# A change to a kernel

A Trainium2 kernel in Tile. Each change is traced through the code before it is run; then its result is given, and at the end why.

## The inputs

From the reference program:

~~~python
D_MODEL = 1024
BATCH = 1
SEQ = 1024
DEPTH = 1
HEAD_DIM = 64
DIL_GROUPS = ((128, 1), (512, 4), (2048, 16))
N_GROUPS = 3
HEADS_PER_GROUP = 4
N_ATTN_HEADS = N_GROUPS * HEADS_PER_GROUP
ATTN_W = N_ATTN_HEADS * HEAD_DIM
ATTN_OUT_W = HEADS_PER_GROUP * HEAD_DIM
BLK = 128
SGU_CHUNK = 128
SGU_GROUPS = 4
SGU_W = 512
SGU_GROUP_W = SGU_W // SGU_GROUPS
N_BRANCH = 2
IN_W = 3 * ATTN_W + 2 * SGU_W + N_BRANCH * D_MODEL
MEM_LEN = 256
MEM_HEADS = 4
MEM_HEAD_DIM = 128
MEM_W = MEM_HEADS * MEM_HEAD_DIM
D_FF = -(-8 * D_MODEL // (3 * 256)) * 256
EPS = 1e-6
kernel_name = "hybrid_dilated_attn_sgu_gated_block"
_drawn_inputs = setup_inputs
def setup_inputs(seed: int = 0) -> dict:
    key = jax.random.key(seed)
    ks = jax.random.split(key, 24)
    f32 = jnp.float32
    def nrm(k, shape, scale):
        return jax.random.normal(k, shape, f32) * scale
    def gain(k, shape):
        return 1.0 + 0.02 * jax.random.normal(k, shape, f32)
    L = DEPTH
    return {
        "x": nrm(ks[0], (BATCH, SEQ, D_MODEL), 1.0),
        "mem": nrm(ks[1], (BATCH, MEM_LEN, D_MODEL), 1.0),
        "g_mix": gain(ks[2], (L, D_MODEL)),
        "w_in": nrm(ks[3], (L, D_MODEL, IN_W), D_MODEL ** -0.5),
        "b_gate": nrm(ks[4], (L, N_BRANCH * D_MODEL), 0.1),
        "w_sgu_spatial": nrm(ks[5], (L, SGU_GROUPS, SGU_CHUNK, SGU_CHUNK), 0.5 * SGU_CHUNK ** -0.5),
        "b_sgu_spatial": 1.0 + nrm(ks[6], (L, SGU_GROUPS, SGU_CHUNK), 0.1),
        "g_sgu": gain(ks[7], (L, SGU_W)),
        "w_branch_attn": nrm(ks[8], (L, ATTN_OUT_W, D_MODEL), ATTN_OUT_W ** -0.5),
        "w_branch_sgu": nrm(ks[9], (L, SGU_W, D_MODEL), SGU_W ** -0.5),
        "w_out": nrm(ks[10], (L, D_MODEL, D_MODEL), D_MODEL ** -0.5),
        "g_cross": gain(ks[11], (L, D_MODEL)),
        "g_mem": gain(ks[12], (L, D_MODEL)),
        "w_q_cross": nrm(ks[13], (L, D_MODEL, MEM_W), D_MODEL ** -0.5),
        "w_kv_cross": nrm(ks[14], (L, D_MODEL, 2 * MEM_W), D_MODEL ** -0.5),
        "w_o_cross": nrm(ks[15], (L, MEM_W, D_MODEL), MEM_W ** -0.5),
        "g_ffn": gain(ks[16], (L, D_MODEL)),
        "w_gate_up": nrm(ks[17], (L, D_MODEL, 2 * D_FF), D_MODEL ** -0.5),
        "w_down": nrm(ks[18], (L, D_FF, D_MODEL), D_FF ** -0.5),
        "g_final": gain(ks[19], (D_MODEL,)),
    }
def setup_inputs(seed=0):
    import zlib
    import numpy as np
    out = dict(_drawn_inputs(seed))
    spreads = {}
    factors = {'g_mix': 5.16,
     'b_gate': 3.449,
     'g_sgu': 8.0,
     'g_cross': 8.0,
     'g_mem': 8.0,
     'g_ffn': 11.137,
     'g_final': 8.031}
    for name, (base, spread) in spreads.items():
        noise = np.random.default_rng([zlib.crc32(name.encode()), seed]).standard_normal(out[name].shape)
        drawn = base * np.exp(spread * noise) if base else spread * noise
        out[name] = __import__('jax').numpy.asarray(drawn.astype(out[name].dtype))
    for name, factor in factors.items():
        out[name] = (out[name] * factor).astype(out[name].dtype)
    return out
~~~

## The kernel

This version passes the check below. Parts that the changes do not touch are left out, as marked.

~~~python
# ... lines 1 to 4 stand in the diff
from concourse.masks import make_identity
from concourse._compat import with_exitstack
F32 = mybir.dt.float32
F32R = mybir.dt.float32r
I32 = mybir.dt.int32
AF = mybir.ActivationFunctionType
ALU = mybir.AluOpType
PSUM = bass.MemoryType.PSUM
P = 128
D = 1024
S = 1024
NK = D // P
NT = S // P
HALF = 512
HD = 64
GROUPS = 3
HPG = 4
ATTN_W = 768
SGU_W = 512
MEM = 256
MH = 4
MEM_W = 512
FF = 2816
NJ = FF // P
EPS = 1e-6
MASKED = 1e30
class Order:
    def __init__(self, limit):
        self.now = 0.0
        self.limit = limit
        self.live = []
        self.waiting = []
    def spawn(self, gen, delay=0.0, key=None):
        self.waiting.append([self.now + delay, gen, key])
    def _advance(self, th):
        try:
            cost, lat = next(th[1])
            self.now += cost
            th[0] = self.now + lat
        except StopIteration:
            self.live.remove(th)
    def _chains(self):
        while True:
            while self.waiting and len(self.live) < self.limit:
                self.live.append(self.waiting.pop(0))
            for th in self.live:
                if th[0] <= self.now:
                    self._advance(th)
                    break
            else:
                return
    def run(self, main):
        for cost, _ in main:
            self.now += cost
            self._chains()
        self.join()
    def busy(self, key=None):
        return any(key is None or th[2] == key for th in self.live + self.waiting)
    def join(self, key=None):
        while self.busy(key):
            self._chains()
            if self.live:
                self.now = max(self.now, min(th[0] for th in self.live))
@with_exitstack
def tile_hybrid_dilated_attn_sgu_gated_block(
    ctx: ExitStack,
    tc: tile.TileContext,
    x: bass.AP,
    mem: bass.AP,
    g_mix: bass.AP,
    w_in: bass.AP,
    b_gate: bass.AP,
    w_sgu_spatial: bass.AP,
    b_sgu_spatial: bass.AP,
    g_sgu: bass.AP,
    w_branch_attn: bass.AP,
    w_branch_sgu: bass.AP,
    w_out: bass.AP,
    g_cross: bass.AP,
    g_mem: bass.AP,
# ... lines 85 to 93 left out
):
# ... lines 95 to 112 left out
    def split(src, hi, lo, pin=False, eng=None):
        i = nc.scalar.activation(hi, src, AF.Copy)
# ... lines 115 to 189 left out
    def turn(hn, g, dst):
        for kk in range(4):
# ... lines 192 to 198 left out
            for k2 in range(2):
                gc = colc[:, g + 2 * kk + k2:g + 2 * kk + k2 + 1]
                p = ps[:, k2 * 256:(k2 + 1) * 256]
                nc.scalar.activation(hi[:, k2], p, AF.Copy, scale=gc)
# ... lines 203 to 210 left out
    order = Order(4)
# ... lines 212 to 220 left out
    def next_w(ahead=2):
        while plan and len(ready_w) < 1 + ahead:
# ... lines 223 to 234 left out
    QK_PAIRS = [(g, pr) for g in range(GROUPS) for pr in range(2)]
    GATES = D // P
    for g in range(GROUPS):
# ... lines 238 to 246 left out
    plan_w(*[chunk256(w_branch_sgu, jj * 256, 0) for jj in range(4)])
# ... lines 248 to 319 left out
    def wino(out, plain_first=False):
# ... lines 321 to 324 left out
        nc.scalar.activation(p1, a, AF.Copy)
# ... lines 326 to 387 left out
    def wino_rows(out):
# ... lines 389 to 397 left out
        for i in range(2):
            nc.scalar.activation(p1[i], a[i], AF.Copy)
# ... lines 400 to 439 left out
    qk_d = dram.tile([GROUPS, 2, 2, P, S], F32, name="qk_d")
    v_d = dram.tile([GROUPS, S, 256], F32, name="v_d")
# ... lines 442 to 463 left out
    def start():
# ... lines 465 to 470 left out
            ss = small.tile([P, 8], F32, name="ss", tag="ss")
            nc.scalar.activation(hn, xs[b], AF.Square, accum_out=ss[:, 0:1])
            r = neg_rsqrt(ss[:, 0:1], 1)
            def scale():
                for n in range(2):
                    ns = slice(n * 512, (n + 1) * 512)
                    nc.vector.scalar_tensor_tensor(hn[:, ns], xs[b][:, ns], r[:, 0:1], gb[n],
                                                   op0=ALU.mult, op1=ALU.mult)
                return hn
            return scale
        def turn_x(hn, b):
            half, t = divmod(b, 4)
            for q in range(2):
                ps = PS("psT")
                for k in range(4):
                    nc.tensor.transpose(ps[:, k * P:(k + 1) * P], hn[:, (4 * q + k) * P:(4 * q + k + 1) * P], ident)
                hi, lo = [fc[QUARTERS[half][q]][hl][:, :, t * P:(t + 1) * P] for hl in range(2)]
                split(ps.rearrange("p (k t) -> p k t", k=4), hi, lo)
        def first(b, ps):
            for n, (al, wl) in enumerate(((0, 0), (1, 0), (0, 1))):
                for k in range(NK):
                    nc.tensor.matmul(ps, lhsT=a_k(0, al, k)[:, b * P:(b + 1) * P], rhs=ws[k // 4][wl][:, k % 4],
                                     start=n == 0 and k == 0, stop=n == 2 and k == NK - 1)
        def warm(n):
            ps = PS("warm")
            for _ in range(n):
                nc.tensor.transpose(ps[:, :P], ident, ident)
        with tc.manual_schedule():
            grow = W("grow"), W("grow")
            for n in range(2):
                nc.scalar.dma_start(grow[n][:1, :], g_mix[:, n * 512:(n + 1) * 512])
            w = []
            for b in range(3):
                load_x(b)
                w.append(start_w())
            load_x(3, 4, 5)
            minus = W("minus")
            nc.vector.memset(minus[:1, :P], -1.0)
            gb = [PS("gb") for _ in range(2)]
            warm(18)
            for n in range(2):
                nc.tensor.matmul(gb[n], lhsT=minus[:1, :P], rhs=grow[n][:1, :], start=True, stop=True)
            warm(10)
            hn = {0: norm_x(0)()}
            ws = [next(w[0])]
            scale1 = norm_x(1)
            ws.append(next(w[1]))
            turn_x(hn.pop(0), 0)
            hn[1] = scale1()
            w.append(start_w())
            load_x(6, 7)
            ws.append(next(w[2]))
            vs = [[H("v") for _ in range(2)] for g in range(2)]
            for b in range(0, NT, 2):
                for c in range(4):
                    g, i = divmod(c, 2)
                    if b and b + 2 < NT and c < 2:
                        hn[b + 2 + i] = norm_x(b + 2 + i)()
                    if i == 0:
                        ps = PS("psv")
                    pi = ps[:, i * 256:(i + 1) * 256]
                    if b == 0 and g == 0:
                        first(i, pi)
                        if i == 0:
                            turn_x(hn.pop(1), 1)
                            hn[2] = norm_x(2)()
                            ws.append(next(w[3]))
                        else:
                            hn[3] = norm_x(3)()
                    else:
                        yield from token_major(ws[2 * g:2 * g + 2], b + i, pi)
                    if b + 2 < NT and c >= 2:
                        turn_x(hn.pop(b + 2 + i), b + 2 + i)
                    if i == 1:
                        o = vs[g][b // 4][:, (b % 4) * 256:(b % 4 + 2) * 256]
                        if g == 0:
                            nc.scalar.activation(o, ps, AF.Copy)
                        else:
                            nc.vector.tensor_copy(o, ps)
        turn_rows(load_rows(ROWS, nc.gpsimd), 52, slice(0, 20), slice(28, 52))
# ... lines 551 to 557 stand in the diff
    def proj_v(g):
        w = [next_w(0), next_w(0)]
        for b4 in range(2):
            t = H("v")
            for b2 in range(2):
                ps = PS("psv")
                for i in range(2):
                    yield from token_major(w, 4 * b4 + 2 * b2 + i, ps[:, i * 256:(i + 1) * 256])
                nc.scalar.activation(t[:, b2 * 512:(b2 + 1) * 512], ps, AF.Copy)
            store_v(g, b4, t)
    class QK:
        def __init__(self, g, pr):
            self.g, self.pr = g, pr
            self.t = [H("q"), H("k")]
        def add(self, which, half, x_, y_):
            g = self.g
            nc.vector.tensor_add(qk_view(g, self.t[which], half * HALF, HALF), by_dil(g, x_), by_dil(g, y_))
        def q(self, half, src):
            g = self.g
            nc.scalar.activation(qk_view(g, self.t[0], half * HALF, HALF), by_dil(g, src), AF.Copy, scale=QSCALE)
        def store(self, which):
            nc.sync.dma_start(qk_d[self.g, self.pr, which], self.t[which])
        def c11(self, a):
            self.q(0, a)
        def c22(self, v, b):
            self.add(1, 1, v, b)
        def c12(self, u, c):
            self.add(1, 0, u, c)
            self.store(1)
        def c21(self, p1, b):
            nc.vector.tensor_add(p1, p1, b)
            self.q(1, p1)
            self.store(0)
    class Act:
        def __init__(self, func, dst, bias_=(None, None)):
            self.func, self.dst, self.bias = func, dst, bias_
            self.t = [H("act") for _ in range(2)]
        def put(self, which, half, src):
            kw = {} if self.bias[which] is None else {"bias": self.bias[which]}
            nc.scalar.activation(self.t[which][:, half * HALF:(half + 1) * HALF], src, self.func, **kw)
        def add(self, which, half, x_, y_):
            nc.vector.tensor_add(x_, x_, y_)
            self.put(which, half, x_)
        def c11(self, a):
            self.put(0, 0, a)
        def c22(self, v, b):
            self.add(1, 1, v, b)
        def c12(self, u, c):
            self.add(1, 0, u, c)
            nc.scalar.dma_start(self.dst[1], self.t[1])
        def c21(self, p1, b):
            self.add(0, 1, p1, b)
            nc.scalar.dma_start(self.dst[0], self.t[0])
    def gate_bias(which, j):
        return colc[:, which * 8 + j:which * 8 + j + 1]
    def load_qk(g, pr):
        qk[g, pr] = [H("q"), H("k")]
        for which in range(2):
            nc.gpsimd.dma_start(qk[g, pr][which], qk_d[g, pr, which])
        if pr == 0:
            d = DIL[g]
            vts[g] = [H("v") for _ in range(2)]
            src = v_d[g].rearrange("(b i r) c -> i r b c", r=d, i=P)
            for t in range(2):
                o = vts[g][t].rearrange("p (n c) -> p n c", c=256)
                if d == 1:
                    nc.gpsimd.dma_start(o, src[:, 0, 4 * t:4 * t + 4])
                elif d == 4:
                    for r in range(2):
                        nc.gpsimd.dma_start(o[:, 2 * r:2 * r + 2], src[:, 2 * t + r])
                else:
                    nc.gpsimd.dma_start(o, src[:, 4 * t:4 * t + 4, 0])
    def units(g):
        if g == 0:
            return [[(0, (0,))]] + [[(b, (b - 1, b))] for b in range(1, 8)]
        if g == 1:
            its = []
            for r in (0, 2):
                its.append([(2 * r, (2 * r,)), (2 * r + 2, (2 * r + 2,))])
                its.append([(2 * r + 1, (2 * r, 2 * r + 1))])
                its.append([(2 * r + 3, (2 * r + 2, 2 * r + 3))])
            return its
        return [[(b, (b,)), (b + 1, (b + 1,))] for b in range(0, 8, 2)]
    def attn_it(g, pr, it, st):
        if (g, pr) not in oT:
            oT[g, pr] = H("oT")
        q, k = qk[g, pr]
        vt = vts[g]
        T = W("T")
        lay = []
        c = 0
        cost = 0.0
        for hh in range(2):
            S_hd = PS("psS")
            cs = c
            for (b, kbs) in it:
                n = len(kbs) * P
                S_ps = S_hd[:, c - cs:c - cs + n]
                nc.tensor.matmul(S_ps, lhsT=q[hh * HD:(hh + 1) * HD, b * P:(b + 1) * P],
                                 rhs=k[hh * HD:(hh + 1) * HD, kbs[0] * P:kbs[0] * P + n], start=True, stop=True)
                lay.append((b, kbs, hh, c, n, S_ps))
                c += n
                cost += n / P * 0.216
        for (b, kbs, hh, c0, n, S_ps) in lay:
            h = 2 * pr + hh
            col = (g * HPG + h) * 8 + b
            bt = bias[g][:, h * P:(h + 1) * P] if g == 2 else bias[g][:, h * 256 + 256 - n:(h + 1) * 256]
            nc.vector.tensor_tensor_reduce(T[:, c0:c0 + n], S_ps, bt, op0=ALU.add, op1=ALU.min,
                                           scale=1.0, scalar=3e38, accum_out=nmx[:, col:col + 1])
            nc.scalar.activation(T[:, c0:c0 + n], T[:, c0:c0 + n], AF.Exp, bias=nmx[:, col:col + 1], scale=-1.0,
                                 accum_out=den[:, col:col + 1])
        yield cost, 3.0
        E_ps = PS("psE")
# ... lines 671 to 676 stand in the diff
        else:
            nc.vector.tensor_copy(ET[:, :c], E_ps[:, :c])
        yield c / P * 0.107, 1.8
        for (b, kbs, hh, c0, n, _) in sorted(lay, key=lambda l: l[0]):
            q4, ob = divmod(b, 4)
            if q4 not in st:
                st[q4] = [PS("psO"), 0]
            O = st[q4][0]
            for j, kb in enumerate(kbs):
                v = vt[kb // 4][:, (kb % 4) * 256 + (2 * pr + hh) * HD:(kb % 4) * 256 + (2 * pr + hh + 1) * HD]
                nc.tensor.matmul(O[hh * HD:(hh + 1) * HD, ob * P:(ob + 1) * P], lhsT=v,
                                 rhs=ET[:, c0 + j * P:c0 + (j + 1) * P],
                                 start=(j == 0), stop=(j == len(kbs) - 1))
            st[q4][1] += 1
            if st[q4][1] == 8:
                d = DIL[g]
                nr = max(1, d // 2)
                o = oT[g, pr].rearrange("p (i r) -> p r i", r=d)
                if d == 1:
# ... lines 696 to 702 stand in the diff
        def add(i):
            if i < len(its):
                load_qk(*its[i])
            yield 0.0, 0.0
        for i, (g, pr) in enumerate(its):
            st = {"n": 0}
            for n, it in enumerate(units(g)):
                order.spawn(attn_it(g, pr, it, st), delay=2.0, key="attn%d" % g)
                if n == 4:
                    order.spawn(add(i + 2), key="load")
            if pr == 1:
                order.spawn(stats(g), key="stats")
        order.spawn(combine(), key="combine")
    vt_s = []
    def sv(tb, c0=0, n=512):
        return vt_s[tb // 4][:, tb % 4, c0:c0 + n]
    ssv = const.tile([P, 16], F32, name="ssv")
    rsv = const.tile([P, 8], F32, name="rsv")
    class SV:
        def put(self, ch, half, src):
            t = H("sv")
            for b2 in range(2):
                o = t[:, b2 * 512:(b2 + 1) * 512]
                nc.scalar.activation(o, src[b2], AF.Gelu_apprx_tanh)
                for i in range(2):
                    tb = 4 * half + 2 * b2 + i
                    nc.scalar.activation(src[b2][:, i * 256:(i + 1) * 256], o[:, i * 256:(i + 1) * 256], AF.Square,
                                         accum_out=ssv[:, ch * 8 + tb:ch * 8 + tb + 1])
            nc.scalar.dma_start(sv_d[4 * half:4 * half + 4, :, ch * 256:(ch + 1) * 256].rearrange("b i c -> i b c"),
                              t.rearrange("p (b c) -> p b c", c=256))
        def add(self, ch, half, x_, y_):
            for a, b in zip(x_, y_):
                nc.vector.tensor_add(a, a, b)
            self.put(ch, half, x_)
        def c11(self, a):
            self.put(0, 0, a)
        def c22(self, v, b):
            self.add(1, 1, v, b)
        def c12(self, u, c):
            self.add(1, 0, u, c)
        def c21(self, p1, b):
            self.add(0, 1, p1, b)
            nc.vector.tensor_add(ssv[:, :8], ssv[:, :8], ssv[:, 8:])
            nc.vector.tensor_copy(rsv, rsqrt(ssv[:, :8], 8, SGU_W))
    def sgu_start():
        ws_f = W("wsf")
        nc.sync.dma_start(ws_f.rearrange("p (g s) -> p g s", g=4), w_sgu_spatial[0].rearrange("g t s -> t g s"))
        for g in range(4):
            nc.gpsimd.affine_select(ws_f[:, g * P:(g + 1) * P], ws_f[:, g * P:(g + 1) * P], pattern=[[-1, P]],
                                    compare_op=ALU.is_ge, fill=0.0, base=0, channel_multiplier=1)
        sguc = H("sguc")
        consts_["sguc"] = sguc
        nc.sync.dma_start(sguc[:, 512:1024], bass.AP(tensor=b_sgu_spatial.tensor, offset=b_sgu_spatial.offset,
                                                     ap=[[0, P], [1, 512]]))
        yield 0.0, 4.0
        ps = PS("pst")
        for g in range(4):
            nc.tensor.transpose(ps[:, g * P:(g + 1) * P], ws_f[:, g * P:(g + 1) * P], ident)
        nc.vector.tensor_copy(sguc[:, :512], ps)
        yield 0.43, 0.0
    def sgu_load():
        for half in range(2):
            nc.gpsimd.dma_start(vt_s[half], sv_d[4 * half:4 * half + 4].rearrange("b i c -> i b c"))
    def sgu_norm():
        for tb in range(NT):
            nc.vector.tensor_scalar(sv(tb), sv(tb), rsv[:, tb:tb + 1], None, op0=ALU.mult)
    yS, yA = [], []
    def spatial():
        sguc = consts_["sguc"]
        for g in range(4):
            t = BIG("yS", (P, 2, S))
            yh, yl = t[:, 0], t[:, 1]
            ut = H("u")
            nc.gpsimd.dma_start(ut, u_d[g])
            for half in range(2):
                ps = PS("psm")
                for i in range(4):
                    tb = half * 4 + i
                    nc.tensor.matmul(ps[:, i * P:(i + 1) * P], lhsT=sv(tb, g * P, P),
                                     rhs=sguc[:, g * P:(g + 1) * P], start=True, stop=True)
                m = W("m")
                bsb = sguc[:, 512 + g * P:512 + (g + 1) * P][:, None, :].to_broadcast([P, 4, P])
                nc.vector.scalar_tensor_tensor(m.rearrange("p (a t) -> p a t", a=4),
                                               ps.rearrange("p (a t) -> p a t", a=4), colc[:, 16 + g:17 + g], bsb,
                                               op0=ALU.mult, op1=ALU.add)
                hs = slice(half * HALF, (half + 1) * HALF)
                nc.vector.tensor_mul(m, m, ut[:, hs])
                split(m, yh[:, hs], yl[:, hs])
                yield 0.86, 0.0
            yS.append((yh, yl))
    sc_d = dram.tile([GROUPS, 2, HPG, S], F32, name="sc_d")
    wt_d = dram.tile([GROUPS, HPG, S], F32, name="wt_d")
# ... lines 795 to 802 stand in the diff
        stT = W("stT")
        for w_, t in enumerate((nmx, den)):
            nc.tensor.transpose(ps[:32, w_ * P:(w_ + 1) * P], t[:, g * 32:(g + 1) * 32], ident)
        nc.vector.tensor_copy(stT[:32, :256], ps[:32, :256])
        d = DIL[g]
        stat = W("stat")
        for w_ in range(2):
            q = nc.sync if g < 2 else (nc.scalar, nc.gpsimd)[w_]
            q.dma_start(sc_d[g, w_].rearrange("h (b q) -> (h b) q", q=P), stT[:32, w_ * P:(w_ + 1) * P])
            src = sc_d[g, w_].rearrange("h (r c i) -> h c r i", r=d, i=64 // d)
            for h in range(HPG):
                q.dma_start(
                    stat[h * 16:(h + 1) * 16, w_ * 64:(w_ + 1) * 64].rearrange("p (r i) -> p r i", r=d), src[h])
        yield 0.22, 0.0
        for w_ in range(2):
            nc.gpsimd.tensor_copy(comb(3 * w_ + g).rearrange("p (i r) -> p i r", r=d),
                                  stat[:64, w_ * 64:(w_ + 1) * 64].rearrange("p (r i) -> p i r", r=d))
    def combine():
        while order.busy("stats"):
            yield 0.0, 1.0
        low, tot = comb(6), comb(7)
        nc.vector.tensor_tensor(low, comb(0), comb(1), op=ALU.min)
        nc.vector.tensor_tensor(low, low, comb(2), op=ALU.min)
        for g in range(3):
            nc.vector.tensor_sub(comb(g), low, comb(g))
        n_, dn_ = [consts_["comb"][:64, i * 192:(i + 1) * 192] for i in range(2)]
        nc.scalar.activation(n_, n_, AF.Exp)
        nc.vector.tensor_mul(dn_, dn_, n_)
        nc.vector.tensor_add(tot, comb(3), comb(4))
        nc.vector.tensor_add(tot, tot, comb(5))
        nc.vector.reciprocal(low, tot)
        for g in range(3):
            nc.vector.tensor_mul(comb(g), comb(g), low)
            nc.scalar.dma_start(wt_d[g].rearrange("h (c i) -> (h c) i", i=64), comb(g))
        wbc = {}
        for pr in range(2):
            for g in range(3):
                t = wbc[g, pr] = H("wbc")
# ... lines 841 to 846 stand in the diff
            nc.vector.tensor_add(oT[0, pr], oT[0, pr], oT[1, pr])
            nc.vector.tensor_add(oT[0, pr], oT[0, pr], oT[2, pr])
            y = H("yAh", F32R), H("yAl", F32R)
            split(oT[0, pr], *y)
            yA.append(y)
            yield 0.0, 0.0
    mg = [[None] * 4 for _ in range(2)]
    def branch_sgu(jj):
        wb = next_w(1)
        t = big.tile([P, 2, 1024], F32, name="mg", tag="b")
        for j2 in range(2):
            nc.gpsimd.dma_start(t[:, :, j2 * 512:(j2 + 1) * 512],
                                sig_d[1, 2 * jj + j2].rearrange("p (h t) -> p h t", h=2))
        for half in range(2):
            mg[half][jj] = t[:, half]
            hs = slice(half * HALF, (half + 1) * HALF)
            for j2 in range(2):
                cs = slice(j2 * P, (j2 + 1) * P)
                ps = PS("psb")
                yield from mm3(ps, [(wb[0][:, i, cs], wb[1][:, i, cs], yS[i][0][:, hs], yS[i][1][:, hs])
                                    for i in range(4)], T512)
                m = mg[half][jj][:, j2 * 512:(j2 + 1) * 512]
                nc.vector.tensor_mul(m, m, ps)
    def branch_attn():
        wb = [next_w(1), next_w(0)]
        for half in range(2):
            hs = slice(half * HALF, (half + 1) * HALF)
            for jj in range(4):
                ga = H("sig")
                nc.gpsimd.dma_start(ga.rearrange("p (j t) -> p j t", j=2),
                                    sig_d[0, 2 * jj:2 * jj + 2, :, hs].rearrange("j p t -> p j t"))
                for j2 in range(2):
                    j = 2 * jj + j2
                    w, cs = wb[j // 4], slice((j % 4) * P, (j % 4 + 1) * P)
                    ps = PS("psa")
                    yield from mm3(ps, [(w[0][:, i, cs], w[1][:, i, cs], yA[i][0][:, hs], yA[i][1][:, hs])
                                        for i in range(2)], T512)
                    g = ga[:, j2 * 512:(j2 + 1) * 512]
                    nc.vector.tensor_mul(g, g, ps)
                nc.vector.tensor_add(mg[half][jj], mg[half][jj], ga)
    mem_ = {}
    def mem_norm():
        mt = [H("mem") for _ in range(2)]
        junk = H("junk")
        ss = small.tile([P, 8], F32, name="ss", tag="ss")
        for i in range(2):
            nc.sync.dma_start(mt[i], mem[0, i * P:(i + 1) * P, :])
            nc.scalar.activation(junk, mt[i], AF.Square, accum_out=ss[:, i:i + 1])
        r = neg_rsqrt(ss[:, :2], 2)
        for i in range(2):
            nc.vector.tensor_scalar(mt[i], mt[i], r[:, i:i + 1], None, op0=ALU.mult)
        yield 0.0, 11.0
        mT = [BIG(f"mT{hl}", (P, 8, MEM)) for hl in range(2)]
        mem_["mT"] = mT
        yield from turn(mt, G_MEM, lambda kk: tuple(mT[hl][:, 2 * kk:2 * kk + 2, :] for hl in range(2)))
    def mem_kv(step):
        if step == 0:
            order.join("mem")
            mem_["kT"] = [H("kTh", F32R), H("kTl", F32R)]
        if step == 2:
            mem_["vm"] = [H("vmh", F32R), H("vml", F32R)]
        mT, kT, vm = mem_["mT"], mem_["kT"], mem_.get("vm")
        if step < 2:
            for h in (2 * step, 2 * step + 1):
                w = next_w(1)
                ps = PS("psk")
                yield from mm3(ps[:, :MEM], [(w[0][:, k], w[1][:, k], mT[0][:, k], mT[1][:, k]) for k in range(NK)],
                               T256)
                split(ps[:, :MEM], kT[0][:, h * MEM:(h + 1) * MEM], kT[1][:, h * MEM:(h + 1) * MEM])
        else:
            ch = step - 2
            w = [next_w(1), next_w(1 if step == 2 else 0)]
            ps = PS("psv")
            for mb in range(2):
                yield from mm3(ps[:, mb * 256:(mb + 1) * 256],
                               [(mT[0][:, k, mb * P:(mb + 1) * P], mT[1][:, k, mb * P:(mb + 1) * P],
                                 w[k // 4][0][:, k % 4], w[k // 4][1][:, k % 4]) for k in range(NK)], T256)
            vv = [t.rearrange("p (m c) -> p m c", m=2)[:, :, ch * 256:(ch + 1) * 256] for t in vm]
            split(ps.rearrange("p (m c) -> p m c", m=2), vv[0], vv[1])
    h = []
# ... lines 927 to 941 left out
    def seven(kp, raw, weights, combine, done, tail, after=None, todo=()):
# ... lines 943 to 957 left out
        for s_ in range(7):
# ... lines 959 to 963 left out
            for block in [[k] for k in range(kp - t_)] + [list(range(kp - t_, kp))]:
                n0 = s_ * kp + block[0]
                while n_prep < min(n0 + 4, len(steps)):
# ... lines 967 to 985 left out
        while todo:
# ... lines 987 to 1007 left out
    def out_proj():
# ... lines 1009 to 1028 left out
        def after(s_, block):
            if block[-1] == 3 and s_ in (4, 6):
                for i in range(2):
                    order.spawn(norm_half(cT, int(s_ == 6), i, G_CROSS, "cT"),
# ... lines 1033 to 1039 left out
    def q_proj(half):
        order.join("c%d" % half)
# ... lines 1042 to 1098 left out
    def spawn_cross(half):
        for hp in range(2):
            st = {}
            for t4 in range(4):
                order.spawn(cross_it(half, hp, t4, st), delay=1.5, key="x%d" % half)
    wos = []
    def cross_out(half):
        order.join("x%d" % half)
# ... lines 1107 to 1109 left out
        for t4 in range(4):
# ... lines 1111 to 1127 left out
            if t4 % 2 == 1:
                order.spawn(norm_ff(half, t4 // 2), key="f%d" % half)
    raw_f, hm = {}, {}
    def norm_ff(half, i):
# ... lines 1132 to 1149 left out
        for kk in range(2):
            for c in range(2):
# ... lines 1152 to 1158 left out
                for k2 in range(2):
                    g = G_FFN + 4 * c + 2 * kk + k2
                    nc.scalar.activation(t[:, k2], ps[:, k2 * 256:(k2 + 1) * 256], AF.Copy, scale=colc[:, g:g + 1])
                split(t, *[fc_kk(names[c], hl, kk)[:, :, cs] for hl in range(2)])
                yield 0.43, 0.3
    def ff_plain(j):
        wg, wu = next_w(0), next_w(0)
        t = H("hmf")
        for half in range(2):
            order.join("f%d" % half)
# ... lines 1169 to 1214 left out
    def down():
# ... lines 1216 to 1244 left out
        def combine(s_, k):
            e, o = even[k], odd.get(k)
            if s_ == 0:
                nc.vector.tensor_sub(e[:, lo_], e[:, hi_], e[:, lo_])
            elif s_ == 2:
                nc.vector.tensor_add(o[:, lo_], o[:, lo_], e[:, lo_])
            elif s_ == 3:
                nc.vector.scalar_tensor_tensor(e[:, lo_], o[:, hi_], -1.0, e[:, lo_], op0=ALU.mult, op1=ALU.subtract)
        ys, ssq = {}, {}
        def square(tb, c):
            if c == 0 and tb % 2 == 0 and tb < 4 or c == 1 and tb % 2 == 0 and tb >= 4:
                ys[tb // 2] = big.tile([P, 2, D], F32, name="y", tag="b")
            if tb not in ssq:
                ssq[tb] = small.tile([P, 8], F32, name="ss", tag="ssf", bufs=4)
            y = ys[tb // 2][:, tb % 2]
            cs = slice(c * HALF, (c + 1) * HALF)
            nc.scalar.activation(y[:, cs], h[tb][:, cs], AF.Square, accum_out=ssq[tb][:, c:c + 1])
        def finish(tb):
            y = ys[tb // 2][:, tb % 2]
            ss = ssq[tb]
            nc.vector.tensor_add(ss[:, 4:5], ss[:, 0:1], ss[:, 1:2])
            r = neg_rsqrt(ss[:, 4:5], 1)
            for c in ((0, 1) if tb < 4 else (1, 0)):
                cs = slice(c * HALF, (c + 1) * HALF)
                if tb < 4:
                    nc.scalar.activation(y[:, cs], h[tb][:, cs], AF.Copy, scale=r[:, 0:1])
                    nc.gpsimd.tensor_mul(y[:, cs], y[:, cs], ng[:, cs])
                elif c == 1:
                    nc.scalar.activation(y[:, cs], y[:, cs], AF.Copy, scale=r[:, 0:1])
                else:
                    nc.vector.scalar_tensor_tensor(y[:, cs], h[tb][:, cs], r[:, 0:1], ng[:, cs],
                                                   op0=ALU.mult, op1=ALU.mult)
                if tb == NT - 1:
                    (nc.sync if c == 0 else nc.scalar).dma_start(out[0, tb * P:(tb + 1) * P, cs], y[:, cs])
            if tb < NT - 1:
                nc.sync.dma_start(out[0, tb * P:(tb + 1) * P, :], y)
        def done(s_, t, ps):
            u, l = t, 4 + t
            if s_ < 2:
                return [lambda: add_into(s_, t, ps)]
            add_into(s_, t, ps)
            if s_ == 4:
                return [lambda: square(u, 0), lambda: square(u, 1), lambda: finish(u)]
            if s_ == 5:
                def rest():
                    square(l, 1)
                    y = ys[l // 2][:, l % 2]
                    nc.gpsimd.tensor_mul(y[:, HALF:], h[l][:, HALF:], ng[:, HALF:])
                return [rest]
            if s_ == 6:
                square(l, 0)
                finish(l)
        yield from seven(KP, raw, wd, combine, done, 4)
    def main():
        yield from start()
        x_sums()
        yield from proj_v(2)
        yield from wino_rows(SV())
        for g, pr in QK_PAIRS:
            yield from wino(QK(g, pr))
        for j in (0, 2):
            yield from wino(Act(AF.Gelu_apprx_tanh, (u_d[j], u_d[j + 1])))
        for j in range(GATES):
            if j == 1:
                wo_sums(0, 4)
            if j == GATES - 1:
                order.spawn(mem_norm(), key="mem")
            yield from wino(Act(AF.Sigmoid, (sig_d[0, j], sig_d[1, j]), (gate_bias(0, j), gate_bias(1, j))))
        vt_s.extend(big.tile([P, 4, SGU_W], F32, name="sv", tag="b") for _ in range(2))
        with tc.manual_schedule():
            load_qk(0, 0)
            load_bias()
            yield from mem_kv(0)
            sgu_load()
            yield from mem_kv(1)
            load_qk(0, 1)
            order.spawn(sgu_start(), key="sgu")
            yield from mem_kv(2)
            spawn_attn()
            yield from mem_kv(3)
        sgu_norm()
        order.join("sgu")
# ... lines 1327 to 1336 stand in the diff
        yield from q_proj(0)
        spawn_cross(0)
        yield from q_proj(1)
        order.join("x0")
        spawn_cross(1)
        yield from cross_out(0)
        yield from cross_out(1)
        yield from ff_plain(0)
        for j in range(1, NJ):
            yield from wino(Hidden(j), plain_first=j == 1)
            if j % 3 == 0 and j < 13:
                wd_sums(j - 3, min(j, KP))
        yield from down()
    order.run(main())
def _bias_table():
    import numpy as np
    import math
    def pow2(n):
        start = 2.0 ** (-8.0 / n)
        return [start ** (i + 1) for i in range(n)]
    n = GROUPS * HPG
    c = 2 ** int(math.floor(math.log2(n)))
    s = pow2(c) + pow2(2 * c)[0::2][: n - c]
    slopes = np.array(sorted(s, reverse=True), dtype=np.float32).reshape(GROUPS, HPG)
    tab = np.empty((P, 2560), np.float32)
    steps = (np.arange(P)[:, None] + P) - np.arange(2 * P)[None, :]
    ok = (steps >= 0) & (steps <= 128)
    for g, d in ((0, 1), (1, 4)):
        dist = (np.clip(steps, 0, None) * d).astype(np.float32)
        for h in range(HPG):
            tab[:, g * 1024 + h * 256:g * 1024 + (h + 1) * 256] = np.where(ok, slopes[g, h] * dist, np.float32(MASKED))
    st = np.arange(P)[:, None] - np.arange(P)[None, :]
    ok = (st >= 0) & (st % 2 == 0)
    dist = (np.clip(st, 0, None) * 8).astype(np.float32)
    for h in range(HPG):
        tab[:, 2048 + h * P:2048 + (h + 1) * P] = np.where(ok, slopes[2, h] * dist, np.float32(MASKED))
    return tab
_INS = ["x", "mem", "g_mix", "w_in", "b_gate", "w_sgu_spatial", "b_sgu_spatial", "g_sgu", "w_branch_attn",
        "w_branch_sgu", "w_out", "g_cross", "g_mem", "w_q_cross", "w_kv_cross", "w_o_cross", "g_ffn",
        "w_gate_up", "w_down", "g_final"]
_OUTS = [((1, S, D), "float32")]
def kernel(**inputs):
    import numpy as _np
    import concourse.bacc as _bacc
    import concourse.tile as _tile
    from concourse import mybir as _mybir
    from concourse.bass_utils import run_bass_kernel_spmd as _run
    nc = _bacc.Bacc("TRN2", target_bir_lowering=False, num_devices=1)
    arrays, args = {}, []
    consts = {"bias_tab": _bias_table()}
    for name in _INS + list(consts):
        a = _np.ascontiguousarray(inputs[name] if name in inputs else consts[name])
        arrays[f"in_{name}_dram"] = a
        args.append(nc.dram_tensor(f"in_{name}_dram", a.shape, _mybir.dt.from_np(a.dtype), kind="ExternalInput").ap())
    for i, (shape, dtype) in enumerate(_OUTS):
        dt = _mybir.dt.from_np(_np.dtype(dtype))
        args.append(nc.dram_tensor(f"out_{i}_dram", shape, dt, kind="ExternalOutput").ap())
    with _tile.TileContext(nc) as tc:
        tile_hybrid_dilated_attn_sgu_gated_block(tc, *args)
    r = _run(nc, [arrays], core_ids=[0])
    return r.results[0]["out_0_dram"]
~~~

## The check

Each version is built for the chip and then run in the instruction-level simulator with its race detector on. The run must end, and the outputs must be finite and agree with the reference within bounds. A version can fail by a data race, a semaphore race, a deadlock, NaN or inf, wrong values, a read of memory that it has not written, or a refusal by the build. The simulator fills memory that was never written with NaN and refuses most reads of bytes that still belong to an earlier tile. Tile gives a tile its slot at its first write; tiles of one tag take their slots in the order in which the code first writes them, while other ready work may be reordered; a deadlock over slots is found when the kernel is built.

## Change 1, to the kernel above

~~~diff
--- before.py
+++ after.py
@@ -1,4 +1,5 @@
 from contextlib import ExitStack
+from itertools import islice
 import concourse.bass as bass
 import concourse.tile as tile
 from concourse import mybir
@@ -551,7 +552,7 @@
         for g in range(2):
             for b4 in range(2):
                 store_v(g, b4, vs[g][b4])
-    qk, vts, oT = {}, {}, {}
+    qk, vts, oT, exps = {}, {}, {}, {}
     def store_v(g, b4, t):
         nc.sync.dma_start(v_d[g, b4 * 512:(b4 + 1) * 512].rearrange("(b i) c -> i b c", i=P),
                           t.rearrange("p (b c) -> p b c", c=256))
@@ -671,6 +672,7 @@
         for j in range(c // P):
             nc.tensor.transpose(E_ps[:, j * P:(j + 1) * P], T[:, j * P:(j + 1) * P], ident)
         ET = W("ET")
+        exps[g] = exps.get(g, 0) + 1
         st["n"] += 1
         if st["n"] % 2:
             nc.scalar.activation(ET[:, :c], E_ps[:, :c], AF.Copy)
@@ -696,7 +698,10 @@
                     o = o[:, :, q4 * 512:(q4 + 1) * 512]
                 else:
                     o = o[:, q4 * nr:(q4 + 1) * nr, :]
-                nc.scalar.activation(o, O.rearrange("p (r i) -> p r i", r=nr), AF.Copy)
+                if d == 1:
+                    nc.scalar.activation(o, O.rearrange("p (r i) -> p r i", r=nr), AF.Copy)
+                else:
+                    nc.vector.tensor_copy(o, O.rearrange("p (r i) -> p r i", r=nr))
         yield c / P * 0.2, 0.0
     def spawn_attn():
         its = [(g, pr) for g in range(GROUPS) for pr in range(2)]
@@ -795,8 +800,8 @@
     def comb(i):
         return consts_["comb"][:64, i * 64:(i + 1) * 64]
     def stats(g):
-        while order.busy("attn%d" % g):
-            yield 0.0, 1.0
+        while exps.get(g, 0) < 2 * len(units(g)):
+            yield 0.0, 0.5
         if g == 0:
             consts_["comb"] = H("comb")
         ps = PS("pst")
@@ -841,6 +846,8 @@
                 for hh in range(2):
                     src = wt_d[g, 2 * pr + hh:2 * pr + hh + 1, :]
                     (nc.scalar, nc.gpsimd)[hh].dma_start(t[hh * HD:(hh + 1) * HD, :], src.to_broadcast([HD, S]))
+        while any(order.busy("attn%d" % g) for g in range(GROUPS)):
+            yield 0.0, 1.0
         for pr in range(2):
             for g in range(3):
                 nc.vector.tensor_mul(oT[g, pr], oT[g, pr], wbc[g, pr])
@@ -1327,10 +1334,12 @@
         yield from spatial()
         for jj in range(2):
             yield from branch_sgu(jj)
+        third = branch_sgu(2)
+        yield from islice(third, 8)
         for g in range(GROUPS):
             order.join("attn%d" % g)
-        for jj in range(2, 4):
-            yield from branch_sgu(jj)
+        yield from third
+        yield from branch_sgu(3)
         order.join("combine")
         yield from branch_attn()
         yield from out_proj()
~~~

### Trace

1. Hunks in order.
   - An import of `islice`.
   - A new dict `exps` beside `qk, vts, oT`.
   - In `attn_it`, `exps[g] = exps.get(g, 0) + 1` after the transposes of `T` into `E_ps`. No memory is touched.
   - The evacuation of `psO` into `oT[g, pr]` goes to VectorE for d = 4 and d = 8, and stays on ScalarE for d = 1.
   - `stats(g)` waits on the count rather than on `busy("attn%d")`. This moves the reads of `nmx` and `den`, the write of the `comb` tile, and the DRAM tiles `sc_d` and `wt_d`.
   - `combine` gets a wait on all attn chains between the `wbc` loads and the `oT` multiplies.
   - In `main`, eight steps of `branch_sgu(2)` run before the joins on attn. This touches tag "b" (`mg`), `psb` and `next_w`.

2. The count. `units(0)` gives 1 + 7 = 8 items, `units(1)` 2 × 3 = 6, `units(2)` 4. `spawn_attn` spawns each list for `pr` 0 and 1, so the totals are 16, 12 and 8, and `2 * len(units(g))` is 16, 12 and 8. Each `attn_it` raises the count once. The wait is met exactly when the last item passes its second stage, so it is neither early nor endless.

3. Are `nmx` and `den` complete when `stats(g)` transposes them? Both accumulators are written in the first stage, by `accum_out=nmx[:, col:col + 1]` and `accum_out=den[:, col:col + 1]`, before `yield cost, 3.0`. The increment comes after that yield. Columns are (g·4 + h)·8 + b. For g = 1, h runs 0..3 over both pairs and b runs 0..7, so columns 32..63 are all written; `t[:, g * 32:(g + 1) * 32]` reads exactly these. The writes precede the read in code, so Tile puts a RAW edge on each. That suspicion closes.

4. Can a polling chain starve the others? `Order(4)` admits four chains, first in first out. `stats(g)` is spawned after every item of g, so when it is live those items are live or finished. `combine` is last. Even with `stats(2)` and `combine` polling, two places are left to items. The polls yield `0.0, 0.5` and `0.0, 1.0`, so `th[0]` lies beyond `now`, `_chains` returns, and `join` advances `now`. `combine` waits on attn, and attn never waits on `combine`. No host loop arises.

5. Does `combine` read `oT` before its last write? `oT[g, pr]` is written in the third stage. The new loop `while any(order.busy("attn%d" % g) for g in range(GROUPS))` holds the multiplies until all items have ended, so the write of the second half of `oT[2, 1]` precedes `nc.vector.tensor_mul(oT[g, pr], oT[g, pr], wbc[g, pr])` in code. The `g` of the generator expression is its own and harms nothing.

6. The slot order of `wbc` is the riskier point. Six `wbc` tiles come from `H` and can now be written in code while the last items of g = 2 still owe their third stage, so `vts[2]` is still held. Suppose a `wbc` load waits for a `vts[2]` slot: does that release need anything queued behind the load? The loads sit on the ScalarE and GpSimd queues. By then `stats(2)` has ended, so every g = 2 item is past its second stage and its ET copy is earlier in code. What remains is `v` matmuls on TensorE and the evacuation, which for d = 8 is now `nc.vector.tensor_copy`. Vector work of `combine` that precedes the loads depends on `sc_d` reads and one Exp, not on `wbc`. So neither blocked queue holds anything the release needs.

7. Could `oT[2, 1]` itself be first written after `wbc`, and so queue behind it for a slot? The live cap matters. The last chains are it1, it2, it3, it4, `stats(2)`, `combine`. `combine` becomes live only when two of the first five have ended. `stats(2)` ends only after it4's second stage. Bunched start: it1's first stage ends at 0.86 and its third stage runs at about 6.1 to 6.9. it4's second stage runs at about 6.9 to 7.3, and it2, first in the live list and ready at about 6.95, ends next. So `q4 = 0` (8 units from it1 and it2) is evacuated before `combine` enters. Were the order reversed, `vts[2]` would still be released by matmuls into `psO`; how many buffers `psO` has is left out. On the traced order `oT[2, 1]` has its slot first.

8. The vector copy's operands. For d = 4, `nr` = 2, `o[:, q4 * 2:(q4 + 1) * 2, :]` is [128, 2, 256] and `O.rearrange("p (r i) -> p r i", r=2)` is [128, 2, 256]. For d = 8, `nr` = 4 and both are [128, 4, 128]. It has one PSUM input and an SBUF output; the Trainium skill's PSUM page allows VectorE one tensor input from PSUM and makes reads free of dtype limits. The matmul writes are ordered before it, and bank safety between engines is Tile's from the dependence on `O`. Its Vector neighbours are tracked by Tile as well.

9. `islice(third, 8)`. It takes exactly eight values and leaves `third` suspended; `yield from third` goes on from there, and a shorter generator would simply end early. The number of steps in `mm3` is left out, so the stop may fall inside an open `psb` group. During the joins attn matmuls run into `psS`, `psE`, `psO` and `pst`. Does this break the accumulation? Two live tiles never share a bank, so a `start=True` elsewhere clears bits only in its own bank (the zero region of the Trainium skill's PSUM page). `Order.run` already lets chains in after every step of `branch_sgu`, with `psb` open in the same manner. A held slot does not stop attn: the TTs that free `S_hd` depend on its matmuls and on the bias, not on `psb`.

10. The earlier `mg` tile. `branch_sgu(2)` takes its tag "b" slot and its weights before the attn joins. The four `yS` and four `mg` tiles must coexist anyway, as `yS` is read to the end of `branch_sgu(3)`. With two `mg` earlier, the third needs the seventh of these places. The `sv` tiles end with `spatial`, which precedes in code. Attn's visible tiles come from `H`, `W` and `PS`. Where `load_bias` puts its tiles is left out; if that were tag "b", the `mg` load could wait for attn, so a little doubt remains. Calls to `next_w` keep their order, since no chain calls it.

11. The other order in `main`: `order.join("combine")` still precedes `branch_attn`, which reads `yA`. `comb` is made in `stats(0)` before its users: `stats(1)` and `stats(2)` come later in the FIFO, but could one pass its count first? Group 1's twelfth item must enter after `stats(0)` is live and group 0's items are older, so the `comb` name exists when `stats(1)` reaches its tail. `combine` waits for all three.

12. Weighing. The count is exact, `oT` is guarded by the new wait, and the copy is legal. The riskiest new access is the load of `wbc` before attn ends; it closes with TensorE free to release `vts[2]`. The remaining doubt is slot counts and the bias tiles' tag in lines left out. The forecast is that the version passes.

Verdict before the run: it passes the check (chance of passing: 83 in 100).

### Result

The version passed the check. It also gave the right result on a Trainium2 chip.

## Why change 1 passed

A near version read memory that it had not written, or went out of bounds:

~~~text
RuntimeError: Attempt to read data for sbuf tensor oT_4901 (id: 573) accessed memory that's potentially conflicting with
  - k_4312 (line 107, id: 501)
~~~

From that version to this one:

~~~diff
--- before.py
+++ after.py
@@ -847,4 +847,6 @@
                     src = wt_d[g, 2 * pr + hh:2 * pr + hh + 1, :]
                     (nc.scalar, nc.gpsimd)[hh].dma_start(t[hh * HD:(hh + 1) * HD, :], src.to_broadcast([HD, S]))
+        while any(order.busy("attn%d" % g) for g in range(GROUPS)):
+            yield 0.0, 1.0
         for pr in range(2):
             for g in range(3):
~~~

The riskiest spot is `combine`. `stats(g)` now leaves its wait once `exps.get(g, 0)` reaches `2 * len(units(g))`. That shows every item is past its second stage, but `oT[g, pr]` is written in the third, after `yield c / P * 0.107, 1.8`. So `while order.busy("stats")` alone no longer implies a finished `oT`.

The added `while any(order.busy("attn%d" % g) for g in range(GROUPS))` restores that: every evacuation is issued in code before `nc.vector.tensor_mul(oT[g, pr], oT[g, pr], wbc[g, pr])`, and Tile then orders the read after the write.

The near version differs only by these two lines. Its message reports a read of `oT_4901` meeting bytes that may still belong to `k_4312`, so part of that `oT` was unwritten. The tile is likely `oT[2, 1]`, the last to finish, and the read likely that multiply; the message gives neither. The rule is from the code and the message: a dependence tracked in code order cannot make a read wait for a write issued later.

The early statistics themselves are safe, because `nmx` and `den` are complete after the first stage and the count rises later.

The trace in hindsight. The forecast was right. Step 5 decided it: it saw that the third stage writes `oT` and named the loop that holds the multiplies. The last step nevertheless ranked the `wbc` load above this read as the riskiest access; the near run points to the read. The counts 16, 12 and 8 and columns 32 to 63 recount correctly.

Step 7 rested on an assumed bunched start, and steps 6, 7, 9 and 10 on slot counts, tags and `mm3` steps that are left out. The result settles for this build that the early `wbc` loads, the split `branch_sgu(2)` and the Vector evacuation build and run, on the chip too. It does not show the schedule that step 7 supposed.

To carry over. When a wait is loosened from "chain ended" to "stage passed", list every buffer that later code relied on it for, and check that those written in later stages, here `oT`, have their own wait in code before the first read.
